# A change to a kernel

A Trainium2 kernel in raw Bass. Each change is traced through the code before it is run; then its result is given, and at the end why.

## The inputs

From the reference program:

~~~python
D_MODEL = 1024
BATCH = 1
SEQ = 512
DEPTH = 1
GRID_W = 64
CTX_LEN = 256
N_Q_HEADS = 8
N_KV_HEADS = 2
HEAD_DIM = 64
GROUP = N_Q_HEADS // N_KV_HEADS
ATTN_DIM = N_Q_HEADS * HEAD_DIM
KV_DIM = N_KV_HEADS * HEAD_DIM
CONV_DIM = D_MODEL - ATTN_DIM
MIX_DIM = ATTN_DIM + CONV_DIM
CONV_K = 3
OFF_K = ATTN_DIM
OFF_V = OFF_K + KV_DIM
OFF_B = OFF_V + KV_DIM
OFF_C = OFF_B + CONV_DIM
OFF_U = OFF_C + CONV_DIM
MIX_IN_DIM = OFF_U + CONV_DIM
D_FF = 2816
N_MOD = 9
ROPE_THETA = 10000.0
Q_BLOCK = 128
ATTN_SCALE = HEAD_DIM ** -0.5
EPS = 1e-6
CHUNK = 64
N_META = 16
DN_HEADS = 8
DN_DK = 128
DN_DV = 256
DN_CONV = 4
DN_QK = DN_HEADS * DN_DK
DN_V = DN_HEADS * DN_DV
SB_HEADS = 8
SB_DH = 128
SB_W = SB_HEADS * SB_DH
SB_BLOCK = 128
D_FF_2 = -(-8 * D_MODEL // (3 * 256)) * 256
PROJ_WIDTH = 2 * DN_QK + 2 * DN_V + 2 * DN_HEADS + 3 * SB_W + 2 * D_MODEL
RMS_EPS = 1e-6
L2_EPS = 1e-6
_drawn_inputs = setup_inputs
def setup_inputs(seed=0):
    out = dict(first_inputs(seed))
    for name, value in second_inputs(seed + 1).items():
        if name != "x":
            out[name + "_2"] = value
    return out
def setup_inputs(seed=0):
    import zlib
    import numpy as np
    out = dict(_drawn_inputs(seed))
    spreads = {}
    factors = {'norm_ffn1': 5.793,
     'q_norm': 8.0,
     'k_norm': 8.0,
     'attn_out_norm': 4.316,
     'conv_out_norm': 4.358,
     'norm_ffn2': 6.478,
     'norm_mix_gain_2': 4.062,
     'dn_out_norm_gain_2': 8.0,
     'sb_q_norm_gain_2': 27.492,
     'sb_k_norm_gain_2': 26.957,
     'norm_ffn_gain_2': 12.953}
    for name, (base, spread) in spreads.items():
        noise = np.random.default_rng([zlib.crc32(name.encode()), seed]).standard_normal(out[name].shape)
        drawn = base * np.exp(spread * noise) if base else spread * noise
        out[name] = __import__('jax').numpy.asarray(drawn.astype(out[name].dtype))
    for name, factor in factors.items():
        out[name] = (out[name] * factor).astype(out[name].dtype)
    return out
~~~

## The kernel

This version passes the check below. Parts that the changes do not touch are left out, as marked.

~~~python
from contextlib import ExitStack
import concourse.bass as bass
from concourse import mybir
BASE = 16512
TOP = 229344
P = 128
F32 = mybir.dt.float32
F32R = mybir.dt.float32r
ALU = mybir.AluOpType
ACT = mybir.ActivationFunctionType
AX = mybir.AxisListType
D = 1024
KT = 8
TX = 512
TC = 256
T1 = TX + TC
T2 = 528
NH = 8
FF = 22
FF_PARTS = [(0, 8), (8, 7), (15, 7)]
CH = 128
EPS = 1e-6
SMALL = {}
# ... lines 24 to 30 left out
NSMALL = _at
CONST = {}
# ... lines 33 to 37 left out
NCONST = _at
# ... lines 39 to 42 left out
    def ada(j):
        plan.extend(("w_ada", 8 * j + i, 8, False) for i in range(8))
    def ffn(n):
        for p, (f0, nf) in enumerate(FF_PARTS):
            for f in range(f0, f0 + nf):
                plan.append((f"w_in{n}", f, 8, True))
                plan.append((f"w_in{n}", FF + f, 8, True))
            plan.extend((f"w_out{n}_{p}", o, nf, True) for o in range(KT))
# ... lines 51 to 82 left out
def width(ap):
    n = 1
    for d in ap.shape[1:]:
        n *= d
    return n
class Queues:
    def __init__(self, nc, ctx):
        self.nc = nc
        self.ctx = ctx
        self.engines = {"pe": nc.tensor, "act": nc.scalar, "dve": nc.vector, "pool": nc.gpsimd, "sp": nc.sync}
        self.queue = {e: [] for e in self.engines}
        self.sem = {e: self.semaphore(f"s_{e}") for e in ("pe", "act", "dve", "pool")}
        self.count = {e: 0 for e in self.sem}
        self.seen = {e: {} for e in self.engines}
        self.dma_count = {}
        self.table = None
        self.clock = {e: 0.0 for e in self.engines}
        self.dma_clock = 0.0
        self.done = {}
    def semaphore(self, name):
        return self.ctx.enter_context(self.nc.semaphore(name))
    def wait(self, eng, after):
        for tok in after:
            if tok is None:
                continue
            name, sem, value = tok
            if self.seen[eng].get(name, 0) < value:
                self.seen[eng][name] = value
                self.queue[eng].append(lambda e, sem=sem, value=value: e.wait_ge(sem, value))
    def when(self, after):
        return max((self.done[t[0], t[2]] for t in after if t is not None), default=0.0)
    def do(self, eng, instruction, after=(), mark=True, cost=300.0):
# ... lines 115 to 122 left out
        sem = self.sem[eng]
        self.queue[eng].append(lambda e: instruction(e).then_inc(sem, 1))
        self.done[eng, self.count[eng]] = self.clock[eng]
        return self.last(eng)
    def last(self, eng):
        return (eng, self.sem[eng], self.count[eng])
    def dma(self, eng, out, in_, name_sem, after=()):
        name, sem = name_sem
        self.wait(eng, after)
        self.dma_count[name] = self.dma_count.get(name, 0) + 16
        self.queue[eng].append(lambda e: e.dma_start(out, in_).then_inc(sem, 16))
        self.clock[eng] = max(self.clock[eng], self.when(after)) + 50.0
        self.dma_clock = max(self.dma_clock, self.clock[eng]) + 1500.0
        self.done[name, self.dma_count[name]] = self.dma_clock + 1500.0
        return (name, sem, self.dma_count[name])
    def act(self, out, in_, func, after=(), **kw):
        cost = 0.83 * width(out) + 100.0
        if func in (ACT.Exp, ACT.Ln, ACT.Silu, ACT.Sigmoid) and self.table not in ("exp", func):
            cost += 1300.0
        if func in (ACT.Exp, ACT.Ln) and self.table != "exp":
            self.queue["act"].append(lambda e: e.preload_act_table_set("natural_log_exp_and_others"))
            self.table = "exp"
        elif func in (ACT.Silu, ACT.Sigmoid):
            self.table = func
        return self.do("act", lambda e: e.activation(out, in_, func, **kw), after, cost=cost)
    def copy(self, out, in_, after=()):
        return self.act(out, in_, ACT.Copy, after)
    def tt(self, out, a, b, op, after=(), eng="dve"):
        return self.do(eng, lambda e: e.tensor_tensor(out, a, b, op), after,
                       cost=(2.25 if eng == "pool" else 1.04) * width(out) + 70.0)
    def ts(self, out, a, s1, s2, op0, op1, after=(), eng="dve"):
        if s2 is None:
            return self.do(eng, lambda e: e.tensor_scalar(out, a, s1, None, op0), after,
                           cost=0.7 * width(out) + 70.0)
        return self.do(eng, lambda e: e.tensor_scalar(out, a, s1, s2, op0, op1), after,
                       cost=0.7 * width(out) + 70.0)
    def stt(self, out, a, s, b, op0, op1, after=()):
        return self.do("dve", lambda e: e.scalar_tensor_tensor(out=out, in0=a, scalar=s, in1=b, op0=op0, op1=op1),
                       after, cost=1.04 * width(out) + 70.0)
    def mm(self, out, lhsT, rhs, start, stop, after=(), mark=True):
        fast = lhsT.dtype == F32R
        return self.do("pe", lambda e: e.matmul(out, lhsT, rhs, start=start, stop=stop), after, mark,
                       cost=max(width(out) / 2.4, 107.0) if fast else max(1.68 * width(out), 107.0))
    def tr(self, out, in_, ident, after=(), mark=True):
        return self.do("pe", lambda e: e.transpose(out, in_, ident), after, mark, cost=109.0)
class Mem:
    def __init__(self, nc, at):
        self.nc, self.at = nc, at
    def put(self, name, shape, dt=F32):
        n = 4
        for d in shape[1:]:
            n *= d
        t = self.nc.alloc_sbuf_tensor_at(name, shape, dt, offset=self.at)
        self.at += (n + 31) // 32 * 32
        assert self.at <= TOP, (name, self.at - TOP)
        return t
class Bank:
    def __init__(self, ap):
        self.ap = ap
        self.free = []
        self.taken = None
class Pool:
    def __init__(self, banks, q=None):
        self.banks = banks
        self.n = 0
        self.q = q
    def take(self):
        if self.q is not None:
            b = min((b for b in self.banks if b.free is not b.taken), key=lambda b: self.q.when(b.free))
            b.taken = b.free
            return b
        b = self.banks[self.n % len(self.banks)]
        self.n += 1
        return b
class Weights:
    RAW = 4
    PARTS = 3
    AHEAD = 2
    def __init__(self, q, mem, dram, plan):
        self.q, self.dram, self.plan = q, dram, plan
        sb = lambda name, dt: mem.put(name, [P, 8, P], dt)
        self.raw = [sb(f"w_raw{i}", F32) for i in range(self.RAW)]
        self.hi = [sb(f"w_hi{i}", F32R) for i in range(self.PARTS)]
        self.lo = [sb(f"w_lo{i}", F32R) for i in range(self.PARTS)]
        self.sems = [(f"s_w{i}", q.semaphore(f"s_w{i}")) for i in range(self.RAW)]
        self.loaded = []
        self.raw_free = {}
        self.part_free = []
        self.split = {}
        self.n_split = 0
        self.n_unit = 0
        self.used = 0
        self.now = None
        self.lo_engine = "dve"
        self.pump()
    def pump(self):
        while len(self.loaded) < len(self.plan):
            n = len(self.loaded)
            if n >= self.RAW and n - self.RAW not in self.raw_free:
                break
            name, i, nt, _ = self.plan[n]
            s = n % self.RAW
            self.loaded.append(self.q.dma("sp", self.raw[s][:, 0:nt, :].rearrange("p a b -> p (a b)"),
                                          self.dram[name][i], self.sems[s], self.raw_free.get(n - self.RAW, ())))
    def split_next(self):
        n = self.n_split
        self.n_split += 1
        name, i, nt, parts = self.plan[n]
        if not parts:
            return
        s = n % self.RAW
        m = self.used
        self.used += 1
        r = m % self.PARTS
        free = [self.part_free[m - self.PARTS]] if m >= self.PARTS else []
        raw, hi, lo = self.raw[s][:, 0:nt, :], self.hi[r][:, 0:nt, :], self.lo[r][:, 0:nt, :]
        t_hi = self.q.copy(hi, raw, [self.loaded[n], *free])
        t_lo = self.q.tt(lo, raw, hi.bitcast(F32), ALU.subtract, [self.loaded[n], t_hi, *free], eng=self.lo_engine)
        self.raw_free[n] = (t_hi, t_lo)
        self.split[n] = (hi, lo, [t_hi, t_lo])
        self.pump()
    def next(self, key):
        n = self.n_unit
        self.n_unit += 1
        name, i, nt, parts = self.plan[n]
        assert (name, i) == key, (key, self.plan[n])
        while self.n_split < len(self.plan) and self.n_split <= n + self.AHEAD:
            if self.used - len(self.part_free) >= self.PARTS and self.plan[self.n_split][3]:
                break
            self.split_next()
        self.now = n
        if parts:
            return self.split[n]
        return self.raw[n % self.RAW][:, 0:nt, :], None, [self.loaded[n]]
    def release(self, tok):
        if self.plan[self.now][3]:
            self.part_free.append(tok)
        else:
            self.raw_free[self.now] = (tok,)
            self.pump()
BLOCKED = "blocked"
def weave(q, streams):
    live = [[s, ()] for s in streams]
    def advance(x):
        x[1] = next(x[0], None)
        if x[1] is None:
            live.remove(x)
# ... lines 270 to 277 left out
def drive(main, filler, ratio):
    owed = 0.0
    for _ in main:
        owed += ratio
        while owed >= 1:
            owed -= 1
            if next(filler, "end") == "end":
                owed = -1e9
    for _ in filler:
        pass
def run(steps):
    while True:
        try:
            next(steps)
        except StopIteration as e:
            return e.value
def program(nc, ins, out):
    with ExitStack() as ctx:
        q = Queues(nc, ctx)
        build(q, ins, out)
        block = ctx.enter_context(nc.Block())
        for name, reg in (("pe", block.tensor), ("act", block.scalar), ("dve", block.vector),
                          ("pool", block.gpsimd), ("sp", block.sync)):
            def run(eng, name=name):
                for step in q.queue[name]:
                    step(eng)
            reg(run)
COLS1 = [(0, 512), (512, 256)]
COLSX = [(0, 512)]
COLS2 = [(0, 264), (264, 264)]
def halves(ap, cols):
    if cols == COLS2:
        return ap.rearrange("p (a b) -> p a b", a=2)[:, :, 0:264]
    return ap[:, 0:sum(n for _, n in cols)]
def as_halves(ap, cols):
    return ap.rearrange("p (a b) -> p a b", a=2) if cols == COLS2 else ap
class Ops:
    def __init__(self, q, mem, ins):
        self.q = q
        self.small = mem.put("small", [P, NSMALL])
        self.const = mem.put("const", [P, NCONST])
        self.t_rstd = None
        self.t_small = q.dma("act", self.small[:], ins["small"], ("s_load", q.semaphore("s_load")))
        self.t_const = q.dma("act", self.const[:], ins["const"], ("s_load2", q.semaphore("s_load2")))
    def sm(self, name, i=0, n=1, rows=(0, P)):
        a, _ = SMALL[name]
        return self.small[rows[0]:rows[1], a + i:a + i + n]
    def cs(self, name, r=P, n=P, i=0):
        a, _ = CONST[name]
        return self.const[0:r, a + i * P:a + i * P + n]
    def product_steps(self, key, xh, xl, cols, pool, ready):
        q = self.q
        wh, wl, t_w = self.W.next(key)
        b = pool.take()
        nt = wh.shape[1]
        tok = None
        for k in range(nt):
            after = [*(t_w if k == 0 else ()), *(b.free if k == 0 else ()),
                     ready[k] if isinstance(ready, list) else ready]
            for i, (c0, n) in enumerate(cols):
                for p, (w, x) in enumerate(((wh, xh), (wh, xl), (wl, xh))):
                    end = i == len(cols) - 1 and k == nt - 1 and p == 2
                    tok = q.mm(b.ap[:, i * 512:i * 512 + n], w[:, k, :], x[:, k, c0:c0 + n], k == 0 and p == 0,
                               k == nt - 1 and p == 2, after, mark=end)
                    after = ()
            if k < nt - 1:
                yield ()
        self.W.release(tok)
        return b, tok
    def product(self, *args):
        return run(self.product_steps(*args))
    def parts(self, hi, lo, src, after=(), eng="dve"):
        t = self.q.copy(hi, src, after)
        return self.q.tt(lo, src, hi.bitcast(F32), ALU.subtract, [t, *after], eng=eng)
    def rstd(self, src, scale, eps, v, t, y, after):
        q = self.q
        b = q.act(t, src, ACT.Ln, [*after, self.t_const, self.t_rstd], scale=scale, bias=self.cs("eps", n=1))
        a = q.ts(v, src, scale, eps, ALU.mult, ALU.add, [b])
        c = q.act(y, t, ACT.Exp, [b], scale=-0.5)
        q.stt(t, y, -0.5, v, ALU.mult, ALU.mult, [c])
        q.tt(t, t, y, ALU.mult)
        self.t_rstd = q.stt(y, t, 1.5, y, ALU.add, ALU.mult)
        return a, self.t_rstd
class Stats:
    def __init__(self, o, acc, sq, cols):
        self.o, self.acc, self.sq, self.cols = o, acc, sq, cols
        self.n = 0
        self.free = [None, None]
        self.t = None
    def add(self, src, after):
        q, i = self.o.q, self.n % 2
        if self.n == 0:
            self.t = q.act(self.acc, src, ACT.Square, after)
        else:
            a = q.act(self.sq[i], src, ACT.Square, [*after, self.free[i]])
            self.t = q.tt(self.acc, self.acc, self.sq[i], ALU.add, [a, self.t], eng="pool")
            self.free[i] = self.t
        self.n += 1
    def finish(self, pool, dim, v, t, y, after=()):
        q, cols = self.o.q, self.cols
        b = pool.take()
        for i, (c0, n) in enumerate(cols):
            m = q.mm(b.ap[:, 512 * i:512 * i + n], self.o.cs("ones"), self.acc[:, c0:c0 + n], True, True,
                     [self.t, self.o.t_const, *b.free])
        f, r = self.o.rstd(halves(b.ap, cols), 1.0 / dim, EPS, as_halves(v, cols), as_halves(t, cols),
                           as_halves(y, cols), [m, q.last("dve"), *after])
        b.free = [f]
        return r
def build(q, ins, out):
    nc, ctx = q.nc, q.ctx
    ps = ctx.enter_context(nc.psum_tensor("ps", [P, 8, 512], F32))
    flat = ps[:].rearrange("p a b -> p (a b)")
    mem = Mem(nc, BASE)
    o = Ops(q, mem, ins)
    W = o.W = Weights(q, mem, ins, unit_plan())
    sm, cs = o.sm, o.cs
    def pairs(lo, hi):
        return Pool([Bank(flat[:, i * 1024:(i + 1) * 1024]) for i in range(lo, hi)])
    def singles(lo, hi):
        return Pool([Bank(ps[:, i, :]) for i in range(lo, hi)])
    def load(name, dst, src, after=(), eng="act"):
        return q.dma(eng, dst, src, (name, q.semaphore(name)), after)
    def everyone():
        return [q.last(e) for e in q.sem]
    def barrier(*more):
        toks = everyone() + list(more)
        for eng in q.sem:
            q.wait(eng, toks)
        q.wait("sp", more)
    M = mem.put("M", [P, 9, KT, 2])
    AM = mem.put("AM", [P, 3, KT, 2])
    GM = mem.put("GM", [P, 2, KT, 2])
    sc = mem.put("sc", [P, 16])
    t_sc = q.act(sc[:], sm("c", 0, 16), ACT.Silu, [o.t_small])
    low = mem.at
    high = low + 2 * 4 * TX * 4 + 512
    x_spill = nc.dram_tensor("x_spill", (P, KT, TX), F32).ap()
    h_spill = nc.dram_tensor("h_spill", (P, KT, T2), F32).ap()
    mem = Mem(nc, low)
    mixc = mem.put("mixc", [P, 4, TX])
    att = mem.put("att", [P, 4, TX])
    mem = Mem(nc, high)
    xh = mem.put("x1h", [P, KT, T1], F32R)
    xl = mem.put("x1l", [P, KT, T1], F32R)
    after_xn = mem.at
    X = mem.put("X", [P, KT, T1])
    hh = mem.put("h1h", [P, 8, T1], F32R)
    hl = mem.put("h1l", [P, 8, T1], F32R)
    tm = [mem.put(f"f1_t{i}", [P, T1])[:] for i in range(6)]
    row = mem.put("row", [2, 2, 512])
    def ada(j, pool):
        toks = []
        for u in range(2):
            b = pool.take()
            for v in range(4):
                w, _, t_w = W.next(("w_ada", 8 * j + 4 * u + v))
                w = w.rearrange("p a b -> p (a b)").rearrange("p (a b) -> p a b", a=2)
                for i in range(2):
                    k = 2 * v + i
                    tok = q.mm(b.ap[0:2, 0:512], sc[:, 2 * k:2 * k + 2], w[:, i, :], k == 0, k == KT - 1,
                               [*t_w, *b.free, t_sc], mark=i == 1)
                W.release(tok)
            e = q.copy(row[:, u, :], b.ap[0:2, 0:512], [tok])
            b.free = [e]
            toks.append(e)
        b = pool.take()
        for i in range(8):
            m = q.tr(b.ap[:, 2 * i:2 * i + 2], row[:, i // 4, (i % 4) * P:(i % 4 + 1) * P], cs("ident", 2, 2),
                     [*toks, o.t_const, *b.free], mark=i == 7)
        bias = sm("b_ada", 8 * j, 8).unsqueeze(2).broadcast_to([P, 8, 2])
        b.free = [q.tt(M[:, j, :, :], b.ap[:, 0:16].rearrange("p (a b) -> p a b", b=2), bias, ALU.add, [m])]
    def scales(i, j, gain):
        g = sm(gain, 0, 8).unsqueeze(2).broadcast_to([P, KT, 2])
        return q.stt(AM[:, i, :, :], M[:, j, :, :], 1.0, g, ALU.add, ALU.mult)
    def modulate(X, y, r, groups, A, B, h, l, s):
        out_toks = []
        for k in range(KT):
            t = s[k % len(s)]
            before = [out_toks[k - len(s)]] if k >= len(s) else []
            m = q.tt(t, X[:, k, :], y, ALU.mult, [r, *before], eng="pool" if k % 3 == 2 else "dve")
            for g, (c0, n) in enumerate(groups):
                m = q.ts(t[:, c0:c0 + n], t[:, c0:c0 + n], A(k, g), B(k, g), ALU.mult, ALU.add, [m])
            out_toks.append(o.parts(h[:, k, :], l[:, k, :], t, [m]))
        return out_toks
    def scaled(X, y, r, gain, h, l, s):
        out_toks = []
        for k in range(KT):
            t = s[k % len(s)]
            m = q.stt(t, X[:, k, :], sm(gain, k), y, ALU.mult, ALU.mult, [r, *out_toks[k - len(s):k - len(s) + 1]]
                      if k >= len(s) else [r])
            out_toks.append(o.parts(h[:, k, :], l[:, k, :], t, [m]))
        return out_toks
# ... lines 470 to 501 left out
    GX = [(0, TX)]
    def Af(i):
        return lambda k, g: AM[:, i, k, g:g + 1]
    def Bf(j):
        return lambda k, g: M[:, j, k, g:g + 1]
    def Gf(i):
        return lambda k, g: GM[:, i, k, g:g + 1]
# ... lines 509 to 531 left out
    mem = Mem(nc, after_xn)
    row = mem.put("row2", [2, 2, 512])
    const1 = mem.put("const1", [P, NCONST1])
    t_c1 = load("s_c1", const1[:], ins["const1"], everyone(), "sp")
    def c1(name):
        a, n = CONST1[name]
        return const1[:, a:a + n]
# ... lines 539 to 545 left out
    PT = [mem.put(f"PT{i}", [P, 6, TX]) for i in range(2)]
# ... lines 547 to 552 left out
        raw, v, w, y, sqv = (a[:, 0:T] for a in qkt)
        e = q.copy(raw, halves(b.ap, cols), [tok, q.last("dve"), q.last("pool")])
        b.free = [e]
        a = q.act(sqv, raw, ACT.Square, [e])
        b2 = pool.take()
        for i, (c0, n) in enumerate(cols):
            m = q.mm(b2.ap[:, c0:c0 + n], c1("ones64"), sqv[:, c0:c0 + n], True, True, [a, t_c1, *b2.free])
        f, r = o.rstd(b2.ap[:, 0:T], 1.0 / 64, EPS, v, w, y, [m])
        b2.free = [f]
# ... lines 562 to 568 left out
        b3.free = [x2]
# ... lines 570 to 581 left out
    b.free = [e]
# ... lines 583 to 588 left out
        src = b.ap[:, 0:384].rearrange("p (a b) -> p a b", b=P)
# ... lines 590 to 600 left out
        bb.free = list(all_free)
# ... lines 602 to 680 left out
    mem = Mem(nc, high)
# ... lines 682 to 684 left out
    H = mem.put("H", [P, KT, T2])
    hh = mem.put("h2h", [P, 8, T2], F32R)
    hl = mem.put("h2l", [P, 8, T2], F32R)
    tm = [mem.put(f"f2_t{i}", [P, T2])[:] for i in range(6)]
# ... lines 689 to 691 left out
    XV = H[:, :, 16:T2]
# ... lines 693 to 695 left out
    t = [None] * 8
    for half, (src, gain) in enumerate(((mixc, "conv_out"), (att, "attn_out"))):
        st = Stats(o, (tmx[5], tv[2])[half], [tv[0], tv[1]], COLSX)
        for k in range(4):
            st.add(src[:, k, :], [q.last("dve")])
        r = st.finish(pool, 512, tmx[0], tmx[1], tmx[4], [])
        done = []
        for k in range(4):
            y = (tmx[2], tmx[3])[k % 2]
            m = q.stt(y, src[:, k, :], sm(gain, k), tmx[4], ALU.mult, ALU.mult, [r])
            kk = 4 * (1 - half) + k
            t[kk] = o.parts(mh[:, kk, :], ml[:, kk, :], y, [m])
    st = Stats(o, tmx[5], [tv[0], tv[1]], COLSX)
    for k in range(KT):
        b, tok = o.product(("w_mix_out", k), mh, ml, COLSX, pool, t)
        b.free = [q.stt(XV[:, k, :], b.ap[:, 0:TX], M[:, 5, k, 0:1], XV[:, k, :], ALU.mult, ALU.add,
                        [tok, *t_h])]
        st.add(XV[:, k, :], b.free)
    r = st.finish(pool, D, tmx[0], tmx[1], tmx[4], [q.last("act")])
    t = modulate(XV, tmx[4], r, GX, Af(2), Bf(6), mh, ml, [tmx[0], tmx[1], tmx[2], tmx[3]])
    st = Stats(o, tmx[5], [tv[0], tv[1]], COLSX)
    ffn("2", XV, COLSX, GX, mh, ml, hh[:, :, 0:TX], hl[:, :, 0:TX], Gf(1), pool,
        ([tmx[0], tmx[1]], [tmx[2], tmx[3]]), t, st)
    r = st.finish(pool, D, tmx[0], tmx[1], tmx[4], [q.last("act")])
    st = Stats(o, tm[5], [tm[2], tm[3]], COLS2)
    for k in range(KT):
        m = q.stt(XV[:, k, :], XV[:, k, :], sm("final_norm", k), tmx[4], ALU.mult, ALU.mult, [r])
        st.add(H[:, k, :], [m])
    t_spill = load("s_hsp", h_spill, H[:], everyone(), "sp")
    r = st.finish(pool, D, tm[0], tm[1], tm[4], [q.last("act")])
    t_n = scaled(H, tm[4], r, "norm_mix2", Nh, Nl, [tm[0], tm[1], tm[2], tm[3]])
    barrier(t_spill)
    acc = Mem(nc, low).put("acc", [P, KT, T2])
    pool = pairs(0, 2)
    chain = singles(4, 8)
    chain.q = q
    W.lo_engine = "pool"
    delta_net(o, Mem(nc, after_n), ins, Nh, Nl, t_n, acc, pool, chain)
    barrier()
    stick(o, Mem(nc, after_n), Nh, Nl, acc, pool, chain)
    barrier()
    W.lo_engine = "dve"
    t_h = load("s_hback", H[:], h_spill, [t_spill, *everyone()], "sp")
    pool = pairs(0, 4)
    t = [o.parts(Nh[:, k, :], Nl[:, k, :], acc[:, k, :]) for k in range(KT)]
    st = Stats(o, tm[5], [tm[2], tm[3]], COLS2)
    for k in range(KT):
        b, tok = o.product(("w_o2", k), Nh, Nl, COLS2, pool, t)
        x = as_halves(H[:, k, :], COLS2)
        b.free = [q.tt(x, x, halves(b.ap, COLS2), ALU.add, [tok, t_h])]
        st.add(H[:, k, :], b.free)
    r = st.finish(pool, D, tm[0], tm[1], tm[4], [q.last("act")])
    t = scaled(H, tm[4], r, "norm_ffn_2", Nh, Nl, [tm[0], tm[1], tm[2], tm[3]])
    t = ffn("3", H, COLS2, None, Nh, Nl, hh, hl, None, pool, ([tm[0], tm[1]], [tm[2], tm[3]]), t, None)
    t = load("s_out", out, H[:, :, 16:T2], [t], "sp")
    q.wait("sp", [t])
def delta_net(o, mem, ins, hn_h, hn_l, t_n, acc, pool, chain):
    q, W, sm, cs = o.q, o.W, o.sm, o.cs
    WIDE = [(0, P, 4), (4, 16, 1)]
    GROUPS = [(0, P, 2), (2, P, 2), (4, 16, 1)]
    SIZES = [P] * 4 + [16]
    ha = lambda ap: as_halves(ap, COLS2)
    sel = mem.put("sel", [64, NH * P])
    t_sel = q.dma("sp", sel[:], ins["sel"], ("s_sel", q.semaphore("s_sel")), [q.last(e) for e in q.sem])
    gbt = mem.put("gbt", [64, T2])
    gcol = mem.put("gcol", [P, 5, 16])
    nb = mem.put("nb", [P, 5, 8])
    rm = [mem.put(f"r{i}", [P, T2])[:] for i in range(6)]
    QK = [mem.put(f"qk{s}", [P, 2, T2]) for s in range(3)]
    VV = [mem.put(f"vv{s}", [P, 2, T2]) for s in range(2)]
    ZZ = mem.put("zz", [P, 2, T2])
    craw = mem.put("craw", [P, T2 + 3])
    gB = mem.put("gB", [P, T2])
    DT = mem.put("DT", [P, 5, P])
    AT2 = [mem.put(f"AT{i}", [P, 5, P]) for i in range(2)]
    LT = mem.put("LT", [P, 5, P])
    LM = [mem.put(f"LM{i}", [P, 5, P]) for i in range(2)]
    UT2 = [mem.put(f"UT{i}", [P, 2, 5, P]) for i in range(2)]
    Xm = mem.put("Xm", [P, 5, P])
# ... lines 775 to 778 left out
    S = mem.put("S", [P, 2 * P])
    R = mem.put("R", [P, 2 * P])
    V = mem.put("V", [P, 2 * P])
# ... lines 782 to 784 left out
    q.do("pool", lambda e: e.memset(craw[:], 0.0))
    t_z = q.do("pool", lambda e: e.memset(gbt[:], 0.0))
    b, tok = o.product(("w_proj", 0), hn_h, hn_l, COLS2, pool, t_n)
    za, ea, la = (rm[i][0:8, :] for i in range(3))
    eb = rm[3][32:40, :]
    q.ts(ha(za), halves(b.ap, COLS2)[0:8], sm("dt_bias", 0, 1, (0, 8)), None, ALU.add, None, [tok])
    q.stt(ea, za, -1.0, za, ALU.mult, ALU.max)
    f = q.ts(ha(eb), halves(b.ap, COLS2)[32:40], -1.0, None, ALU.mult, None)
    b.free = [f]
    t = q.act(ea, ea, ACT.Exp, [f], scale=-1.0)
    t = q.act(la, ea, ACT.Ln, [t], bias=1.0)
    q.act(eb, eb, ACT.Exp, [f])
    al = rm[4][0:8, 0:1]
# ... lines 798 to 807 left out
    t_g = q.do("dve", lambda e: e.reciprocal(gbt[32:40, :], eb))
# ... lines 809 to 811 left out
    for c0, n, C in WIDE:
        src = b.ap[0:n, 40 * c0:40 * (c0 + C)].rearrange("p (a b) -> p a b", b=40)
# ... lines 814 to 816 left out
    b.free = [t_col]
    projected, qk_ready, v_ready, z_ready, prepped, turned, inverse, scanned, normed, merged = \
        ({} for _ in range(10))
    last = {}
    def project(h, tiles):
        for i in tiles:
# ... lines 823 to 840 left out
            else:
                dst = QK[h % 3][:, i, :] if i < 2 else VV[h % 2][:, i - 2, :]
                free = normed.get(h - 3) if i < 2 else turned.get(h - 2)
                e = q.copy(ha(craw[:, 3:T2 + 3]), halves(b.ap, COLS2), [tok, last.get("craw"), t_z])
                b.free = [e]
                name, base = (("conv_q", h), ("conv_k", h), ("conv_v", 2 * h), ("conv_v", 2 * h + 1))[i]
                tiles_ = 16 if name == "conv_v" else 8
                def tap(j, dst=dst, name=name, base=base, n=tiles_, e=e, free=free):
                    if j == 0:
                        t = q.ts(dst, craw[:, 0:T2], sm(name, base), None, ALU.mult, None, [e, free])
                    else:
                        t = q.stt(dst, craw[:, j:j + T2], sm(name, j * n + base), dst, ALU.mult, ALU.add)
                    last["craw"] = t
                late.extend(lambda j=j, tap=tap: tap(j) for j in range(4))
# ... lines 855 to 857 left out
    def normalized(h):
        if h < NH:
            qk, vv = QK[h % 3], VV[h % 2]
            while late:
                late.pop(0)()
            t = q.act(qk[:], qk[:], ACT.Silu, [last["craw"]])
            a = q.act(rm[0], qk[:, 0, :], ACT.Square, [t, last.get("ones")])
            v_ready[h] = q.act(vv[:], vv[:], ACT.Silu)
        if h >= 2:
            z_ready[h - 2] = q.act(ZZ[:], ZZ[:], ACT.Silu, [last["z", h - 2]])
        if h >= NH:
            yield ()
            return
        for i in range(2):
            sqv, v, w, y = rm[0], rm[1], rm[2], rm[5]
            if i:
                a = q.act(sqv, qk[:, i, :], ACT.Square, [t, last.get("ones")])
            yield [a]
            b = chain.take()
            b2 = chain.take()
            for (c0, n), bk in zip(COLS2, (b, b2)):
                m = q.mm(bk.ap[:, 0:n], cs("ones"), sqv[:, c0:c0 + n], True, True, [a, *bk.free])
            last["ones"] = m
            for (c0, n), bk in zip(COLS2, (b, b2)):
                f, r = o.rstd(bk.ap[:, 0:n], 1.0, EPS, v[:, c0:c0 + n], w[:, c0:c0 + n], y[:, c0:c0 + n], [m])
                bk.free = [f]
            t_n2 = q.stt(qk[:, i, :], qk[:, i, :], float(P) ** -0.5 if i == 0 else 1.0, y, ALU.mult,
                         ALU.mult, [t, r])
        qk_ready[h] = t_n2
        yield ()
    late = []
    def tok3(ap, c0, n, C):
        return ap[:, c0 * P:c0 * P + C * n].rearrange("p (a b) -> p a b", b=n)
    def wide(ap, n, C):
        return ap.unsqueeze(1).broadcast_to([n, C, n])
    def prepare(h):
        s = h % 2
        qf, kf = (QK[h % 3][:, i, :] for i in range(2))
        v0, v1 = (VV[s][:, i, :] for i in range(2))
        AT, UT, kd, vb, gl = AT2[s], UT2[s], kd2[s], vb2[s], gl2[s]
        bB = rm[3]
        free = scanned.get(h - 2)
        for dst, r in ((gB[:], 0), (bB, 32)):
            for i, (c0, n) in enumerate(COLS2):
                b = chain.take()
                m = q.mm(b.ap[:, 0:n], sel[r:r + 8, h * P:(h + 1) * P], gbt[r:r + 8, c0:c0 + n], True, True,
                         [t_g, t_sel, *b.free])
                t_b = q.copy(dst[:, c0:c0 + n], b.ap[:, 0:n], [m, last.get("gB"), last.get("bB")])
                b.free = [t_b]
            yield ()
        for c0, n, C in WIDE:
            g3 = tok3(gB[0:n, :], c0, n, C)
            col = gcol[0:n, c0:c0 + C, h:h + 1]
            dt = DT[0:n, c0:c0 + C, 0:n]
            for c in range(C):
                t = q.ts(dt[:, c, :], g3[:, c, :], gcol[0:n, c0 + c, h:h + 1], 0.0, ALU.subtract, ALU.min,
                         [t_b, t_col, free, last.get("DT")])
            t = q.act(dt, dt, ACT.Exp, [t])
            q.tt(ekd[0:n, c0:c0 + C].unsqueeze(2), g3[:, :, n - 1:n], col, ALU.subtract)
            t_dt = q.tt(dt, dt, wide(cs("incl", n, n), n, C), ALU.mult, [t])
            t_db = q.tt(LT[0:n, c0:c0 + C, 0:n], dt, tok3(bB[0:n, :], c0, n, C), ALU.mult,
                        [t_dt, t_b], eng="pool")
        last["bB"] = t_db
        t_e = t_dt
        for c0, n, C in WIDE:
# ... lines 923 to 925 left out
        while h not in qk_ready:
            yield BLOCKED
        t_in = qk_ready[h]
        yield [t_in]
        t_u = {}
        for c0, n, C in WIDE:
            b, b2 = chain.take(), chain.take()
            for c in range(C):
                cc = slice((c0 + c) * P, (c0 + c) * P + n)
                m = q.mm(b.ap[0:n, c * n:(c + 1) * n], kf[:, cc], kf[:, cc], True, True, [t_in, *b.free],
                         mark=c == C - 1)
            for c in range(C):
                cc = slice((c0 + c) * P, (c0 + c) * P + n)
                m2 = q.mm(b2.ap[0:n, c * n:(c + 1) * n], kf[:, cc], qf[:, cc], True, True, b2.free,
                          mark=c == C - 1)
            dt, at, lt = (a[0:n, c0:c0 + C, 0:n] for a in (DT, AT, LT))
# ... lines 942 to 950 left out
        for c0, n, C in GROUPS:
# ... lines 952 to 958 left out
        turns, b_free = [], []
        def turn(src, dst, w, c0, n, C):
            b = chain.take()
            for c in range(C):
                m = q.tr(b.ap[0:n, c * P:(c + 1) * P], src[:, (c0 + c) * P:(c0 + c) * P + n], cs("ident"),
                         [v_ready[h], *b.free], mark=c == C - 1)
            ps3 = b.ap[0:n, 0:C * P].rearrange("p (a b) -> p a b", b=P)
            if dst is kd:
                last["kd"] = m
                col = ekd[0:n, c0:c0 + C].unsqueeze(2).broadcast_to([n, C, P])
            else:
                col = gcol[0:n, c0:c0 + C, 8 + h:9 + h].broadcast_to([n, C, P])
            b.free = b_free[:] = [q.tt(dst[0:n, c0:c0 + C, w:w + P], ps3, col, ALU.mult, [m, t_kd])]
        for src, dst, w in ((kf, kd, 0), (v0, vb, 0), (v1, vb, P)):
# ... lines 973 to 1029 left out
    def scan(h):
        s = h % 2
        qf, kf = (QK[h % 3][:, i, :] for i in range(2))
# ... lines 1033 to 1035 left out
        for c, n in enumerate(SIZES):
# ... lines 1037 to 1047 left out
            b = chain.take()
            m = q.mm(b.ap[0:n, 0:256], UT[0:n, 0, c, 0:n], rhs, True, True, [t_r, *inverse[h], *b.free])
            t_v = q.copy(V[0:n, :], b.ap[0:n, 0:256], [m])
            b.free = [t_v]
            yield [t_v]
            bo = chain.take()
            if c < 4:
                b = chain.take()
                m2 = q.mm(b.ap[:, 0:256], kd[0:n, c, :], V[0:n, :], True, True, [t_v, *b.free])
            for x in range(2):
                ob = bo.ap[:, x * P:x * P + n]
                if c:
                    q.mm(ob, S[:, x * P:(x + 1) * P], qf[:, cc], True, False, [t_s, *bo.free], mark=False)
                m = q.mm(ob, V[0:n, x * P:(x + 1) * P], AT[0:n, c, 0:n], c == 0, True, [t_v, *bo.free],
                         mark=x == 1)
            if c < 4:
                if c:
                    t_s = q.stt(S[:], S[:], gl[:, c:c + 1], b.ap[:, 0:256], ALU.mult, ALU.add, [m2, m])
                else:
                    t_s = q.ts(S[:], b.ap[:, 0:256], 1.0, None, ALU.mult, None, [m2, last.get("S")])
                b.free = [t_s]
            t_o = q.copy(O[:, :, cc], bo.ap[:, 0:2 * P].rearrange("p (a b) -> p a b", a=2)[:, :, 0:n],
                         [m, normed.get(h - 2)])
            bo.free = [t_o]
            if c < 4:
                yield [t_s]
        last["S"] = m
        last["O", h] = t_o
        scanned[h] = m
        yield ()
    def norm(h):
        qf, kf = (QK[h % 3][:, i, :] for i in range(2))
        O, y = O2[h % 2], rm[4]
        sqs = (qf, kf)
        for x in range(2):
            a = q.act(sqs[x], O[:, x, :], ACT.Square, [last["O", h], scanned[h]])
        yield [a]
        for i, (c0, n) in enumerate(COLS2):
            b = chain.take()
            for x in range(2):
                m = q.mm(b.ap[:, 0:n], cs("ones"), sqs[x][:, c0:c0 + n], x == 0, x == 1, [a, *b.free])
            f, r = o.rstd(b.ap[:, 0:n], 1.0 / 256, EPS, kf[:, c0:c0 + n], qf[:, c0:c0 + n],
                          y[:, c0:c0 + n], [m])
            b.free = [f]
            yield ()
        for x in range(2):
            q.stt(O[:, x, :], O[:, x, :], sm("dn_gain", x), y, ALU.mult, ALU.mult, [r])
        last["gained"] = q.last("dve")
        while h not in z_ready or (h and h - 1 not in merged):
            yield BLOCKED
        for x in range(2):
            w = q.tt(O[:, x, :], O[:, x, :], ZZ[:, x, :], ALU.mult, [z_ready[h]])
            t = o.parts(oh[:, x, :], ol[:, x, :], O[:, x, :], [w, merged.get(h - 1)], eng="pool")
            yield ()
        normed[h] = t
        yield ()
    def branch(h):
        t_in = normed[h]
        for u in range(2):
            wh, wl, t_w = W.next(("w_bdn", 2 * h + u))
            for j in range(4):
                k8 = 4 * u + j
                b = pool.take()
                for i, (c0, n) in enumerate(COLS2):
                    for k in range(2):
                        for p, (w, x) in enumerate(((wh, oh), (wh, ol), (wl, oh))):
                            end = k == 1 and p == 2
                            tok = q.mm(b.ap[:, 512 * i:512 * i + n], w[:, 2 * j + k, :], x[:, k, c0:c0 + n],
                                       k == 0 and p == 0, end, [*t_w, t_in, *b.free], mark=end and i == 1)
                if j == 3:
                    W.release(tok)
                a = ha(acc[:, k8, :])
                if h == 0:
                    b.free = [q.ts(a, halves(b.ap, COLS2), 1.0, None, ALU.mult, None, [tok])]
                else:
                    b.free = [q.tt(a, a, halves(b.ap, COLS2), ALU.add, [tok])]
                if late:
                    late.pop(0)()
                yield ()
        merged[h] = tok
    def until(done, h):
        if h != -1 and h != -2:
            while h not in done:
                yield BLOCKED
    def units():
        for h in range(NH + 2):
            if h < NH:
                yield from until(projected, h)
            if h >= 2:
                yield from until(projected, ("z", h - 2))
            yield from normalized(h)
# ... lines 1139 to 1157 left out
    def heads(part, *before):
        for h in range(NH):
            for done, back in before:
                yield from until(done, h - back)
            yield from part(h)
    weave(q, [heads(scan, (prepped, 0)), heads(norm, (scanned, 0)), heads(prepare, (scanned, 2)), units(), fills()])
def stick(o, mem, hn_h, hn_l, acc, pool, chain):
    q, W, sm, cs = o.q, o.W, o.sm, o.cs
    SIZES = [P] * 4 + [16]
    ha = lambda ap: as_halves(ap, COLS2)
# ... lines 1168 to 1181 left out
    def gates(base, a, add):
        for k in range(KT):
            b, tok = yield from o.product_steps(("w_proj", base + k), hn_h, hn_l, COLS2, pool, None)
            t = rm[3 + k % 2]
            e = q.act(ha(t), halves(b.ap, COLS2), ACT.Sigmoid, [tok, q.last("dve")])
            b.free = [e]
            q.tt(a[:, k, :], a[:, k, :], t, ALU.mult, [e])
            if add is not None:
                q.tt(add[:, k, :], add[:, k, :], a[:, k, :], ALU.add)
            yield
# ... lines 1192 to 1214 left out
    def spans(jb):
        lo = jb * P
        if T2 - lo > 512:
            return [(lo, 264), (lo + 264, 264)]
        return [(lo, T2 - lo)]
    def scores(h):
        s = h % 2
        qf, kf, vf = (Fs[s][:, i, :] for i in range(3))
        Z, SP, vt = Zs[s], SPs[s], vts[s]
        t_in = [ready[s], state["t"]]
        free = z_used[s]
        for c0, n, C in ((0, P, 4), (4, 16, 1)):
# ... lines 1227 to 1252 left out
    def weights(h):
# ... lines 1254 to 1276 left out
        for c0, w in COLS2:
# ... lines 1278 to 1291 left out
        yield
    def branch(h, t_in):
        wh, wl, t_w = W.next(("w_bsb", h))
        for k in range(KT):
            b = pool.take()
            for i, (c0, n) in enumerate(COLS2):
                for p, (w, x) in enumerate(((wh, oh), (wh, ol), (wl, oh))):
                    tok = q.mm(b.ap[:, 512 * i:512 * i + n], w[:, k, :], x[:, 0, c0:c0 + n], p == 0, p == 2,
                               [*t_w, t_in, *b.free], mark=p == 2 and i == 1)
            a = ha(accs[:, k, :])
            if h == 0:
                b.free = [q.ts(a, halves(b.ap, COLS2), 1.0, None, ALU.mult, None, [tok])]
            else:
                b.free = [q.tt(a, a, halves(b.ap, COLS2), ALU.add, [tok])]
            if k % 2:
                yield
        W.release(tok)
        o_free[0] = tok
    def both(one, two):
        for _ in one:
            yield
            next(two, None)
            yield
        yield from two
# ... lines 1316 to 1319 left out
        def filler(h=h, t_prev=t_o[0]):
            p = project(h + 2) if h + 2 < NH else iter(())
            for _ in zip(range(8), p):
                yield
            if h:
                yield from branch(h - 1, t_prev)
            yield from p
# ... lines 1327 to 1329 left out
def _tiles(np, w, rows=None):
    k, n = w.shape
    return np.ascontiguousarray(w.reshape(k // P, P, n // P, P).transpose(2, 1, 0, 3)).reshape(n // P, P, k)
def _constants(np):
    i = np.arange(P)
    c = np.zeros((P, NCONST), np.float32)
    def put(name, a, at=0):
        c[:, CONST[name][0] + at:CONST[name][0] + at + a.shape[1]] = a
    put("ident", np.eye(P, dtype=np.float32))
    put("ones", np.ones((P, P), np.float32))
    put("tri", (i[:, None] >= i[None, :]).astype(np.float32))
    put("incl", (i[None, :] >= i[:, None]).astype(np.float32))
    put("eps", np.full((P, 1), EPS, np.float32))
    put("strict", (i[None, :] > i[:, None]).astype(np.float32))
    for lv in range(7):
        b = 1 << lv
        m = (i[:, None] // (2 * b) == i[None, :] // (2 * b)) & ((i[:, None] // b) % 2 == 0) & \
            ((i[None, :] // b) % 2 == 1)
        put("level", m.astype(np.float32), lv * P)
    c1 = np.zeros((P, NCONST1), np.float32)
    c1[:, 0:128] = (i[:, None] // 64 == i[None, :] // 64)
    rot = np.zeros((P, P), np.float32)
    for a in range(0, P, 2):
        rot[a + 1, a] = -1.0
        rot[a, a + 1] = 1.0
    c1[:, 128:256] = rot
    tok = np.arange(TX)
    inv = (np.float32(10000.0) ** (-np.arange(16, dtype=np.float32) / np.float32(16))).astype(np.float32)
    row = (tok // 64).astype(np.float32)
    col = (tok % 64).astype(np.float32)
    ang = np.concatenate([row[:, None] * inv, col[:, None] * inv], axis=-1).astype(np.float32)
    pos = (i % 64) // 2
    c1[:, 256:768] = np.cos(ang).T[pos]
    c1[:, 768:1280] = np.sin(ang).T[pos]
    sel = np.zeros((64, NH * P), np.float32)
    for h in range(NH):
        sel[h, h * P:(h + 1) * P] = 1.0
        sel[32 + h, h * P:(h + 1) * P] = 1.0
    return c, c1, sel
def kernel(**inputs):
    import numpy as np
    import concourse.bacc as bacc
    from concourse.bass_utils import run_bass_kernel_spmd
    g = {k: np.asarray(v) for k, v in inputs.items()}
    def cols(v):
        return v.reshape(-1, P).T
    def feat(x):
        return x.T.reshape(KT, P, -1).transpose(1, 0, 2)
    a = {}
    sm = np.zeros((P, NSMALL), np.float32)
    def put(name, v, rows=P):
        s, n = SMALL[name]
        sm[0:rows, s:s + n] = v
    put("b_ada", cols(g["b_ada"][0]))
# ... lines 1384 to 1388 left out
    put("k_norm", np.concatenate([g["k_norm"][0]] * 2)[:, None])
    put("attn_out", cols(g["attn_out_norm"][0]))
    put("conv_out", cols(g["conv_out_norm"][0]))
    put("conv_w", cols(g["conv_w"][0].reshape(-1)))
    put("norm_mix2", cols(g["norm_mix_gain_2"][0]))
    put("norm_ffn_2", cols(g["norm_ffn_gain_2"][0]))
    for n in "qkv":
        put("conv_" + n, cols(g[f"conv_{n}_2"][0].reshape(-1)))
    put("dn_gain", cols(g["dn_out_norm_gain_2"][0]))
    put("sbq", g["sb_q_norm_gain_2"][0][:, None])
    put("sbk", g["sb_k_norm_gain_2"][0][:, None])
    put("a_log", g["dn_a_log_2"][0][:, None], NH)
    put("dt_bias", g["dn_dt_bias_2"][0][:, None], NH)
    put("c", np.stack([cols(g["c"][0]), cols(g["c_ctx"])], axis=2).reshape(P, 16))
    a["small"] = sm
    a["const"], a["const1"], a["sel"] = _constants(np)
    a["x"] = np.concatenate([feat(g["x"][0]), feat(g["ctx"][0])], axis=2).reshape(P, -1)
    a["meta"] = np.ascontiguousarray(feat(g["meta_tokens_2"]))
    a["w_ada"] = np.ascontiguousarray(
        g["w_ada"][0].reshape(4, 2, P, 18, 512).transpose(3, 0, 2, 1, 4)).reshape(72, P, 1024)
    for n, wi, wo in (("1", "w_ffn1_in", "w_ffn1_out"), ("2", "w_ffn2_in", "w_ffn2_out"),
                      ("3", "w_ffn_in_2", "w_ffn_out_2")):
        a[f"w_in{n}"] = _tiles(np, g[wi][0])
        for p, (f0, nf) in enumerate(FF_PARTS):
            a[f"w_out{n}_{p}"] = _tiles(np, g[wo][0][f0 * P:(f0 + nf) * P])
    w = g["w_mix_in"][0]
    k0, k1 = w[:, 512:576], w[:, 576:640]
    order = [w[:, 0:512], k0, k0, k1, k1, w[:, 640:768]]
    for i in range(4):
        for base in (768, 1280, 1792):
            order.append(w[:, base + i * P:base + (i + 1) * P])
    a["w_mix_in"] = _tiles(np, np.concatenate(order, axis=1))
    a["w_mix_out"] = _tiles(np, g["w_mix_out"][0])
    w = g["w_in_2"][0]
    z = np.zeros((D, 24), np.float32)
    order = [w[:, 6144:6152], z, w[:, 6152:6160], z, np.zeros((D, 64), np.float32)]
    for h in range(NH):
        order += [w[:, h * P:(h + 1) * P], w[:, 1024 + h * P:1024 + (h + 1) * P],
# ... lines 1427 to 1436 left out
    ins = {n: nc.dram_tensor("in_" + n, v.shape, F32, kind="ExternalInput").ap() for n, v in a.items()}
    out = nc.dram_tensor("out", (P, KT, TX), F32, kind="ExternalOutput").ap()
    program(nc, ins, out)
    r = run_bass_kernel_spmd(nc, [{"in_" + n: v for n, v in a.items()}], core_ids=[0])
    y = r.results[0]["out"]
    return np.ascontiguousarray(y.transpose(1, 0, 2).reshape(D, TX).T).reshape(1, TX, D)
~~~

## The check

Each version is built for the chip and then run in the instruction-level simulator with its race detector on. The run must end, and the outputs must be finite and agree with the reference within bounds. A version can fail by a data race, a semaphore race, a deadlock, NaN or inf, wrong values, a read of memory that it has not written, or a refusal by the build. The simulator fills memory that was never written with NaN and refuses most reads of bytes that still belong to an earlier tile. The race detector takes semaphore waits and drains, with what follows from them, as order. Queue order serves between TensorE's matmuls and transposes, except in the row-tile case below; on another engine it does not order a compute instruction's write after an earlier compute instruction's read, whatever the distance. It also counts as data races, when nothing orders them, two engines on one PSUM bank and 32-partition quadrant, reads included; two matmuls from different row tiles of one tiling mode into one bank and quadrant; and two Pool instructions in which different Q7 cores both read or both write the same 16 partitions, the cores being counted from each operand's start partition. A wait on an engine's compute instruction covers its earlier compute instructions. Most reads of SBUF or PSUM bytes last written under another tensor's name are refused, padding included.

## Change 1, to the kernel above

~~~diff
--- before.py
+++ after.py
@@ -195,9 +195,9 @@
         self.n += 1
         return b
 class Weights:
-    RAW = 4
-    PARTS = 3
-    AHEAD = 2
+    RAW = 3
+    PARTS = 4
+    AHEAD = 3
     def __init__(self, q, mem, dram, plan):
         self.q, self.dram, self.plan = q, dram, plan
         sb = lambda name, dt: mem.put(name, [P, 8, P], dt)
@@ -248,6 +248,8 @@
         assert (name, i) == key, (key, self.plan[n])
         while self.n_split < len(self.plan) and self.n_split <= n + self.AHEAD:
             if self.used - len(self.part_free) >= self.PARTS and self.plan[self.n_split][3]:
+                break
+            if self.n_split >= len(self.loaded):
                 break
             self.split_next()
         self.now = n
@@ -316,7 +318,6 @@
         self.q = q
         self.small = mem.put("small", [P, NSMALL])
         self.const = mem.put("const", [P, NCONST])
-        self.t_rstd = None
         self.t_small = q.dma("act", self.small[:], ins["small"], ("s_load", q.semaphore("s_load")))
         self.t_const = q.dma("act", self.const[:], ins["const"], ("s_load2", q.semaphore("s_load2")))
     def sm(self, name, i=0, n=1, rows=(0, P)):
@@ -351,13 +352,12 @@
         return self.q.tt(lo, src, hi.bitcast(F32), ALU.subtract, [t, *after], eng=eng)
     def rstd(self, src, scale, eps, v, t, y, after):
         q = self.q
-        b = q.act(t, src, ACT.Ln, [*after, self.t_const, self.t_rstd], scale=scale, bias=self.cs("eps", n=1))
+        b = q.act(t, src, ACT.Ln, [*after, self.t_const], scale=scale, bias=self.cs("eps", n=1))
         a = q.ts(v, src, scale, eps, ALU.mult, ALU.add, [b])
         c = q.act(y, t, ACT.Exp, [b], scale=-0.5)
         q.stt(t, y, -0.5, v, ALU.mult, ALU.mult, [c])
         q.tt(t, t, y, ALU.mult)
-        self.t_rstd = q.stt(y, t, 1.5, y, ALU.add, ALU.mult)
-        return a, self.t_rstd
+        return a, q.stt(y, t, 1.5, y, ALU.add, ALU.mult)
 class Stats:
     def __init__(self, o, acc, sq, cols):
         self.o, self.acc, self.sq, self.cols = o, acc, sq, cols
@@ -423,8 +423,9 @@
     X = mem.put("X", [P, KT, T1])
     hh = mem.put("h1h", [P, 8, T1], F32R)
     hl = mem.put("h1l", [P, 8, T1], F32R)
-    tm = [mem.put(f"f1_t{i}", [P, T1])[:] for i in range(6)]
     row = mem.put("row", [2, 2, 512])
+    tmem = Mem(nc, low)
+    tm = [(tmem if i < 5 else mem).put(f"f1_t{i}", [P, T1])[:] for i in range(6)]
     def ada(j, pool):
         toks = []
         for u in range(2):
@@ -728,7 +729,7 @@
     acc = Mem(nc, low).put("acc", [P, KT, T2])
     pool = pairs(0, 2)
     chain = singles(4, 8)
-    chain.q = q
+    chain.q = pool.q = q
     W.lo_engine = "pool"
     delta_net(o, Mem(nc, after_n), ins, Nh, Nl, t_n, acc, pool, chain)
     barrier()
@@ -755,8 +756,6 @@
     GROUPS = [(0, P, 2), (2, P, 2), (4, 16, 1)]
     SIZES = [P] * 4 + [16]
     ha = lambda ap: as_halves(ap, COLS2)
-    sel = mem.put("sel", [64, NH * P])
-    t_sel = q.dma("sp", sel[:], ins["sel"], ("s_sel", q.semaphore("s_sel")), [q.last(e) for e in q.sem])
     gbt = mem.put("gbt", [64, T2])
     gcol = mem.put("gcol", [P, 5, 16])
     nb = mem.put("nb", [P, 5, 8])
@@ -873,16 +872,15 @@
             if i:
                 a = q.act(sqv, qk[:, i, :], ACT.Square, [t, last.get("ones")])
             yield [a]
-            b = chain.take()
-            b2 = chain.take()
-            for (c0, n), bk in zip(COLS2, (b, b2)):
-                m = q.mm(bk.ap[:, 0:n], cs("ones"), sqv[:, c0:c0 + n], True, True, [a, *bk.free])
+            b = pool.take()
+            for j, (c0, n) in enumerate(COLS2):
+                m = q.mm(b.ap[:, 512 * j:512 * j + n], cs("ones"), sqv[:, c0:c0 + n], True, True, [a, *b.free])
             last["ones"] = m
-            for (c0, n), bk in zip(COLS2, (b, b2)):
-                f, r = o.rstd(bk.ap[:, 0:n], 1.0, EPS, v[:, c0:c0 + n], w[:, c0:c0 + n], y[:, c0:c0 + n], [m])
-                bk.free = [f]
+            f, r = o.rstd(halves(b.ap, COLS2), 1.0, EPS, ha(v), ha(w), ha(y), [m, last.get("l2")])
+            b.free = [f]
             t_n2 = q.stt(qk[:, i, :], qk[:, i, :], float(P) ** -0.5 if i == 0 else 1.0, y, ALU.mult,
                          ALU.mult, [t, r])
+            last["l2"] = t_n2
         qk_ready[h] = t_n2
         yield ()
     late = []
@@ -900,8 +898,8 @@
         for dst, r in ((gB[:], 0), (bB, 32)):
             for i, (c0, n) in enumerate(COLS2):
                 b = chain.take()
-                m = q.mm(b.ap[:, 0:n], sel[r:r + 8, h * P:(h + 1) * P], gbt[r:r + 8, c0:c0 + n], True, True,
-                         [t_g, t_sel, *b.free])
+                m = q.mm(b.ap[:, 0:n], cs("ident")[r:r + 8, r + h:r + h + 1].broadcast_to([8, P]), gbt[r:r + 8, c0:c0 + n], True, True,
+                         [t_g, *b.free])
                 t_b = q.copy(dst[:, c0:c0 + n], b.ap[:, 0:n], [m, last.get("gB"), last.get("bB")])
                 b.free = [t_b]
             yield ()
@@ -1082,14 +1080,14 @@
         for x in range(2):
             a = q.act(sqs[x], O[:, x, :], ACT.Square, [last["O", h], scanned[h]])
         yield [a]
+        b = pool.take()
         for i, (c0, n) in enumerate(COLS2):
-            b = chain.take()
             for x in range(2):
-                m = q.mm(b.ap[:, 0:n], cs("ones"), sqs[x][:, c0:c0 + n], x == 0, x == 1, [a, *b.free])
-            f, r = o.rstd(b.ap[:, 0:n], 1.0 / 256, EPS, kf[:, c0:c0 + n], qf[:, c0:c0 + n],
-                          y[:, c0:c0 + n], [m])
-            b.free = [f]
-            yield ()
+                m = q.mm(b.ap[:, 512 * i:512 * i + n], cs("ones"), sqs[x][:, c0:c0 + n], x == 0, x == 1,
+                         [a, *b.free])
+        f, r = o.rstd(halves(b.ap, COLS2), 1.0 / 256, EPS, ha(kf), ha(qf), ha(y), [m, last.get("gained")])
+        b.free = [f]
+        yield ()
         for x in range(2):
             q.stt(O[:, x, :], O[:, x, :], sm("dn_gain", x), y, ALU.mult, ALU.mult, [r])
         last["gained"] = q.last("dve")
@@ -1103,6 +1101,7 @@
         yield ()
     def branch(h):
         t_in = normed[h]
+        yield [t_in]
         for u in range(2):
             wh, wl, t_w = W.next(("w_bdn", 2 * h + u))
             for j in range(4):
@@ -1361,11 +1360,7 @@
     pos = (i % 64) // 2
     c1[:, 256:768] = np.cos(ang).T[pos]
     c1[:, 768:1280] = np.sin(ang).T[pos]
-    sel = np.zeros((64, NH * P), np.float32)
-    for h in range(NH):
-        sel[h, h * P:(h + 1) * P] = 1.0
-        sel[32 + h, h * P:(h + 1) * P] = 1.0
-    return c, c1, sel
+    return c, c1
 def kernel(**inputs):
     import numpy as np
     import concourse.bacc as bacc
@@ -1401,7 +1396,7 @@
     put("dt_bias", g["dn_dt_bias_2"][0][:, None], NH)
     put("c", np.stack([cols(g["c"][0]), cols(g["c_ctx"])], axis=2).reshape(P, 16))
     a["small"] = sm
-    a["const"], a["const1"], a["sel"] = _constants(np)
+    a["const"], a["const1"] = _constants(np)
     a["x"] = np.concatenate([feat(g["x"][0]), feat(g["ctx"][0])], axis=2).reshape(P, -1)
     a["meta"] = np.ascontiguousarray(feat(g["meta_tokens_2"]))
     a["w_ada"] = np.ascontiguousarray(
~~~

### Trace

1. The hunks in order.
 - `Weights`: `RAW` 4 to 3, `PARTS` 3 to 4, `AHEAD` 2 to 3, touching `w_raw*`, `w_hi*`, `w_lo*`, `s_w*`.
 - `Weights.next`: a break at `self.n_split >= len(self.loaded)`.
 - `Ops.rstd`: the Ln no longer waits for `self.t_rstd`.
 - `build`: `f1_t0` to `f1_t4` move to `low`; `row` now precedes `f1_t5`.
 - `chain.q = pool.q = q`: the two bank pairs of `pairs(0, 2)` are picked by free time.
 - `delta_net`: `sel` and its DMA go.
 - `normalized`: one pair from `pool` replaces two `chain` banks; `last["l2"]` is added.
 - `prepare`: the stationary operand is a broadcast column of `ident`.
 - `norm`: one pair, one `rstd` over both halves, waiting for `last["gained"]`.
 - `branch`: a first `yield [t_in]`.
 - Host: `sel` is no longer built.

2. Weight loads, first trips. `pump` loads n = 0, 1, 2 into slots 0, 1, 2 and stops at n = 3, since 0 is not in `raw_free`. If units 0 to 2 are `w_ada`, `next` at n = 0 passes `split_next` over 0, 1, 2 and breaks at `n_split` = 3 = `len(loaded)`. `release` sets `raw_free[0]` and loads 3. Without the new break `self.loaded[3]` would be missing for a unit with parts; the break closes that.

3. Weight splits, a middle trip. With units n to n+3 all having parts and earlier ones released, splitting n frees its raw slot and pumps n+3, so all four can be split. `used - len(part_free)` reaches 4 only then, and unit n is among the four. `self.part_free[m - self.PARTS]` has m - 4 < `len(part_free)`, so the index exists. Can unit n be reached unsplit? Its raw slot needs n-3 freed: a split unit frees at its split, an `ada` unit at `W.release(tok)` before the next `next`. No such case follows. At the last unit `n_split < len(self.plan)` ends the loop.

4. Weight hazards. A reload of slot s waits for `(t_hi, t_lo)`, or for the PE token of an `ada` unit, and both follow the previous load's full count. Each slot keeps its own semaphore, as the DMA page of the Trainium skill asks for transfers in flight. The fourth `hi`/`lo` pair is reused only after `part_free[m - 4]`. Ordered.

5. Space. Weights go from 10 to 11 tiles of 4096 bytes, so everything later starts 4096 bytes higher. `delta_net` loses `sel`, 1024 * 4 = 4096 bytes per partition, so it nets zero. The first phase drops five tiles of 768 * 4 = 3072, that is 15360, and gains 4096. At `low`, 15360 fits in `high - low` = 16384 + 512 = 16896. The attention and `stick` totals cannot be formed, as their allocations are partly left out.

6. Do the moved `f1_t*` collide with `mixc` and `att`? Both share `low`. `modulate` and `scaled` read `t` on ACT and DVE (through `parts`) and `y` on DVE or Pool. Each `out_toks[k]` follows that k's copy and product, and a consumer's matmuls wait on `ready[k]` for every k. A value written into `mixc` or `att` from such a product follows all those reads. The exact writes (`conv_steps`, `attention_steps`) are left out. Both tensors are later read under their own names in the `Stats` loop, after being produced under those names.

7. `rstd` without `t_rstd`: can Ln overwrite `t` while DVE still reads it for the previous call? The readers are `q.tt(t, t, y, ALU.mult)` and the final `stt`.
 - `Stats.finish` passes `q.last("dve")`, which covers them.
 - `qk_norm`: the copy `e` waits for `q.last("dve")` before Square, and Ln follows on the same queue behind that wait. Covered.
 - `normalized`: i = 1 of head 0 waits for `last["l2"]`, the `t_n2` issued after the final `stt`, which also reads `y`. Later heads do likewise. The first call has no `l2`, but ACT has already waited for `last["craw"]`, a DVE tap issued after the gate arithmetic on `rm[2]`.
 - `norm`: `t` is `qf`, and `y` is `rm[4]`. Head 1 waits for `last["gained"]`, the DVE op after both reads of `y` by head 0.
 - Any call in `stick` sits in left-out lines and cannot be judged here.

8. `norm` buffers. Squares go to `qf` and `kf`; four matmuls read them, two per bank of the pair, `x == 0` starting and `x == 1` stopping. `m` is the last, and TensorE completes matmuls in program order per the TensorE page of the Trainium skill, so Ln into `qf` and the DVE write into `kf` follow every read. The old code worked by halves; the new one waits for both. No early overwrite.

9. PSUM shapes. Columns 512*j to 512*j + 264 stay within one 2 KiB bank each, and `halves` gives `[P, 2, 264]`, matching `ha(v)`. Ln on ACT and `q.ts(v, src, ...)` on DVE read the same banks: `ts` waits for `[b]`, so the reads are ordered. `b.free = [f]` covers both, against the collision rule of the PSUM page.

10. Can `take` run out of banks? It needs `b.free is not b.taken` for one of two pairs. `product_steps` may hold one pair across its yields. `normalized`, `norm` and `branch` take and free between yields, so they need one at a time. Two suffice in the printed lines. Round robin would have handed a held pair to these new takers; the chosen rule excludes it. `stick` gets the same pool: `branch` frees before each yield, and `gates` holds one across its product.

11. `ident` as selector. For r = 32, h = 3 the operand is rows 32 to 39 of column 35, broadcast to `[8, P]`: one at row 35, local row 3. That equals the removed `sel[32:40, 3*P:4*P]`. For r = 0 it is rows 0 to 7 of column h. SBUF source, start partitions equal to those of `gbt[r:r + 8]`, fp32 on both sides, free step 0. `ident` lies in `const`, whose load PE awaited in `ada` through `o.t_const`. The removed `t_sel` is not needed by anything left in print.

12. Waits lost with the `sel` DMA were on SP only. Compute engines keep `barrier(t_spill)`, and SP's weight loads carry their own waits.

13. `branch` now yields before `W.next`. Nothing is held at that point, so no bank or weight is stranded; `merged[h]` still comes at the end. How `fills` steps it is left out. Tokens refer only to work already issued, so no wait cycle follows.

14. Weighing. No fault follows from the printed lines. The riskiest new access is the Ln write into `rm[2]` and `qf` without `t_rstd`; `[m, last.get("l2")]` and `[m, last.get("gained")]` close it in `delta_net`. What remains open is any unseen `rstd` call in `stick`, and the unseen space sums. The forecast is a pass, with a data race as the main alternative.

Verdict before the run: it passes the check (chance of passing: 71 in 100).

### Result

The version passed the check.

## Why change 1 passed

A near version failed with a data race:

~~~text
RaceCondition: Single-core race (core 0)
WRITE(r5_121) without proper synchronization with prior op READ(r5_121) which is DVE instruction #734, but this WRITE is only synchronized with DVE instructions through #733.
Prior Instruction I-25087 : DVE TensorScalarPtr wait:S[s_dve]>=733 out=[dt.float32@qk0_122_set:[[1056, 128], [1, 528]]] in=[dt.float32@qk0_122_set:[[1056, 128], [1, 528]], 0.08838834764831845, dt.float32@r5_121_set:[[528, 128], [1, 528]]] op0=AluOpType.mult reverse0=False op1=AluOpType.mult reverse1=False apply_transpose=False is_tensor_scalar_addr=False is_scalar_tensor_tensor=True is_tensor_tensor_scan=False negate_second_output=False  update:S[s_dve]++1
[cut]
~~~

From that version to this one:

~~~diff
--- before.py
+++ after.py
@@ -878,8 +878,8 @@
             last["ones"] = m
             f, r = o.rstd(halves(b.ap, COLS2), 1.0, EPS, ha(v), ha(w), ha(y), [m, last.get("l2")])
-            last["l2"] = r
             b.free = [f]
             t_n2 = q.stt(qk[:, i, :], qk[:, i, :], float(P) ** -0.5 if i == 0 else 1.0, y, ALU.mult,
                          ALU.mult, [t, r])
+            last["l2"] = t_n2
         qk_ready[h] = t_n2
         yield ()
@@ -1086,5 +1086,5 @@
                 m = q.mm(b.ap[:, 512 * i:512 * i + n], cs("ones"), sqs[x][:, c0:c0 + n], x == 0, x == 1,
                          [a, *b.free])
-        f, r = o.rstd(halves(b.ap, COLS2), 1.0 / 256, EPS, ha(kf), ha(qf), ha(y), [m])
+        f, r = o.rstd(halves(b.ap, COLS2), 1.0 / 256, EPS, ha(kf), ha(qf), ha(y), [m, last.get("gained")])
         b.free = [f]
         yield ()
~~~

The easiest place to break was `rm[5]`, the `y` of `normalized`. Each `rstd` call there writes it on ACT with `q.act(y, t, ACT.Exp, [b], scale=-0.5)`, and the last reader is the DVE instruction `t_n2`, issued after `rstd` returns. The change drops the `t_rstd` wait. Order now comes from `[m, last.get("l2")]` on the Ln, with `last["l2"] = t_n2`; Exp follows Ln through `[b]`.

The near version stored `last["l2"] = r`, the final `stt` inside `rstd`, one DVE instruction too early. Its message names READ(r5_121) by DVE #734, an instruction that itself waits for 733 and multiplies by 0.08838834764831845, which is `float(P) ** -0.5`: `t_n2` at `i == 0`. The write was ordered only through #733, which is `r`. The writing instruction is cut off; it is likely the next call's Exp. The repair's other line, `[m, last.get("gained")]` in `norm`, guards `rm[4]` in the same way; the message says nothing of that buffer.

The deciding rule is stated in the check and shows in the message: a wait on a DVE instruction covers that one and earlier ones, so a DVE token must be the last reader's or a later DVE compute instruction's. The `t_n2` line also stands in the starting kernel, where `self.t_rstd` equally named the final `stt` of some `rstd` call. There the cover was likely a later token, from a call or wait woven in after `yield [a]`; the printed lines do not pin it.

The trace in hindsight. The forecast was right. Step 7 decided it: it followed `y` past `rstd` to "the `t_n2` issued after the final `stt`, which also reads `y`", exactly the read in the near version's message. One phrase there is false: `last["gained"]` is called "the DVE op after both reads of `y` by head 0". `q.last("dve")` is taken right after the two `stt`, so it is the second read itself; the cover still holds. Step 12 says that only SP lost waits, but the matmul in `prepare` also lost its PE wait on `t_sel`, which step 11 had named. Step 14 puts the greatest risk on the Ln writes into `rm[2]` and `qf`; the near version broke on `rm[5]`, the `y` buffer, instead. Steps 6, 7 and 13 rested partly on left-out lines. The pass settles, for the simulator, the doubts about `rstd` calls in `stick`, the space totals, how `fills` steps `branch`, and the two pairs under `pool.q`. It does not settle the chip.

To carry over. When a helper's built-in wait is replaced by tokens that callers pass, check that the tokens cover the last reader of every buffer the helper overwrites, including reads the caller issues after the helper returns.
